# A change to a kernel

A Trainium2 kernel in raw Bass. Each change is traced through the code before it is run; then its result is given, and at the end why.

## The inputs

From the reference program:

~~~python
D_MODEL = 1024
BATCH = 1
SEQ = 1024
DEPTH = 1
DEC_BATCH = 8
DEC_SEQ = 4
PAST_LEN = 512
PAGE_SIZE = 128
NSA_HEADS = 8
NSA_KV_HEADS = 2
NSA_GROUP = NSA_HEADS // NSA_KV_HEADS
NSA_HEAD_DIM = 64
NSA_WIDTH = NSA_HEADS * NSA_HEAD_DIM
NSA_KV_WIDTH = NSA_KV_HEADS * NSA_HEAD_DIM
CMP_BLOCK = 32
CMP_STRIDE = 16
CMP_HIDDEN = 2 * NSA_HEAD_DIM
SEL_BLOCK = 64
SEL_TOPN = 16
WINDOW = 512
GLA_HEADS = 4
GLA_KEY_WIDTH = D_MODEL // 2
GLA_VAL_WIDTH = D_MODEL
GLA_DK = GLA_KEY_WIDTH // GLA_HEADS
GLA_DV = GLA_VAL_WIDTH // GLA_HEADS
GLA_GATE_RANK = 16
GLA_GATE_TAU = 16.0
GLA_CHUNK = 32
Q_BLOCK = 128
NORM_EPS = 1e-6
NEG_INF = -1e30
TINY = 1e-30
FORCE_BONUS = 1e4
IN_SIZES = (NSA_WIDTH, 6 * NSA_KV_WIDTH, 3 * NSA_HEADS, NSA_WIDTH, GLA_KEY_WIDTH, GLA_KEY_WIDTH, GLA_VAL_WIDTH, GLA_GATE_RANK, GLA_VAL_WIDTH, 2 * D_MODEL)
D_IN = NSA_WIDTH * 2 + 6 * NSA_KV_WIDTH + 3 * NSA_HEADS + 2 * GLA_KEY_WIDTH + 2 * GLA_VAL_WIDTH + GLA_GATE_RANK + 2 * D_MODEL
~~~

The reference program's inputs, by name, type and shape:

~~~text
x_prompt: float32 [1, 1024, 1024]
x_sample: float32 [8, 4, 1024]
cache_k_cmp: float32 [1, 40, 128, 2, 64]
cache_v_cmp: float32 [1, 40, 128, 2, 64]
cache_k_slc: float32 [1, 40, 128, 2, 64]
cache_v_slc: float32 [1, 40, 128, 2, 64]
cache_k_win: float32 [1, 8, 512, 2, 64]
cache_v_win: float32 [1, 8, 512, 2, 64]
state_gla: float32 [1, 8, 4, 128, 256]
page_table: int32 [8, 4]
norm_g: float32 [1, 1024]
w_in: float32 [1, 1024, 6952]
phi_k_pe: float32 [1, 32, 64]
phi_k_w1: float32 [1, 2048, 128]
phi_k_w2: float32 [1, 128, 64]
phi_v_pe: float32 [1, 32, 64]
phi_v_w1: float32 [1, 2048, 128]
phi_v_w2: float32 [1, 128, 64]
gla_alpha_up: float32 [1, 16, 512]
gla_alpha_b: float32 [1, 512]
gla_norm_g: float32 [1, 256]
w_branch_a: float32 [1, 512, 1024]
w_branch_b: float32 [1, 1024, 1024]
w_out: float32 [1, 1024, 1024]
final_norm_g: float32 [1024]
~~~

## The kernel

This version passes the check below. Parts that the changes do not touch are left out, as marked.

~~~python
from contextlib import ExitStack
import concourse.bass as bass
from concourse import mybir
F32 = mybir.dt.float32
FR = mybir.dt.float32r
I32 = mybir.dt.int32
ALU = mybir.AluOpType
ACT = mybir.ActivationFunctionType
AX = mybir.AxisListType.X
P = 128
D = 1024
KT = D // P
SEQ = 1024
PT = SEQ // P
DB, DS = 8, 4
ST = DB * DS
TILES = PT + 1
TOK = SEQ + ST
NF = TOK // 3
PAST, PAGE, NPAGES, NPOOL = 512, 128, 4, 40
H, G, R, HD = 8, 2, 4, 64
# ... lines 22 to 25 left out
GH, DK, DV = 4, 128, 256
# ... lines 27 to 36 left out
def hybrid_step(nc, a, outs):
# ... lines 38 to 47 left out
    def sem(name):
        if name not in sem_names:
            sem_names[name] = spare.pop() if spare else ctx.enter_context(
                nc.semaphore(name if stage == 0 else f"{name}_{stage}"))
        return sem_names[name]
# ... lines 53 to 63 left out
        def link(ins):
            link_count[name] = link_count.get(name, 0) + 1
            ins.then_inc(s, 1)
            eng.wait_ge(s, link_count[name])
        return link
    with ctx:
        ps = ctx.enter_context(nc.psum_tensor("ps", [P, 8, 512], F32))
        ident = at("ident", [P, P], 0)
# ... lines 72 to 76 left out
        HH = 7232
        hH = at("hH", [P, KT, TOK], HH, FR)
        hL = at("hL", [P, KT, TOK], HH + 33792, FR)
        RING = HH + 67584
# ... lines 81 to 87 left out
        NP = 44
# ... lines 89 to 127 left out
        FIRST = len(tiles)
# ... lines 129 to 139 left out
        class Ring:
            def __init__(self, tiles, raw, wH, wL, nraw, whole):
                self.tiles, self.raw, self.wH, self.wL, self.nraw, self.whole = tiles, raw, wH, wL, nraw, whole
            def load(self, eng, c):
                if c >= self.nraw:
                    eng.wait_ge(sem("w_low"), c - self.nraw + 1)
                self.start(eng, c)
# ... lines 147 to 154 left out
            def high(self, act, c):
                self.loaded(act, c)
                if c >= 2:
                    self.tile_done(act, c - 2)
                    act.wait_ge(sem("w_low"), c - 1)
                n = self.tiles[c].kt * self.tiles[c].m
                nc.scalar.activation(self.wH[:, c % 2, 0:n], self.raw[:, c % self.nraw, 0:n], ACT.Copy)\
                    .then_inc(sem("w_high"), 1)
# ... lines 163 to 174 left out
            def products(self, c, n, bank, xH, xL, k0=0, k1=KT):
                t = self.tiles[c]
                for k in range(k0, min(k1, t.kt)):
                    for i, (w, x) in enumerate(((self.wH, xH), (self.wH, xL), (self.wL, xH))):
                        mm = nc.tensor.matmul(ps[0:t.m, bank, 0:NF], w[:, c % 2, t.m * k:t.m * k + t.m],
                                              x[:, k, NF * n:NF * n + NF], start=(k == 0 and i == 0),
                                              stop=(k == t.kt - 1 and i == 2))
                return mm
        ring = Ring(tiles, raw, wH, wL, 3, FIRST)
# ... lines 184 to 190 left out
        NSTG = 5
# ... lines 192 to 213 left out
        NU = 3 * NP
# ... lines 215 to 224 left out
        def slot_stored(eng, u):
            if u >= NSTG:
                eng.wait_ge(sem(f"p_stored{u % NSTG}"), 16 * (u // NSTG))
# ... lines 228 to 231 left out
        def pe_units(pe, count=1):
            for u in units("pe", count):
# ... lines 234 to 238 left out
                ring.products(c, n, bank, hH, hL).then_inc(sem("u_done"), 1)
        def act_units(act, count=1):
            for u in units("act", count):
# ... lines 242 to 245 left out
                nc.scalar.activation(stg[:, u % NSTG, :], ps[:, bank, 0:NF], func,
                                     scale=DK ** -0.5 if t.kind == "gq" else 1.0).then_inc(sem("f_act"), 1)
                if n == 2 and c + 2 < NT:
                    ring.high(act, c + 2)
        def dve_units(dve, count=1):
            for u in units("dve", count):
                c, n, t, bank = unit_of(u)
                if t.kind in ("za", "zb"):
                    dve.wait_ge(sem("f_act"), u + 1)
                    z, x = stg[:, u % NSTG, :], ps[:, bank, 0:NF]
# ... lines 256 to 261 left out
                if n == 2 and c + 2 < NT:
                    ring.low(dve, c + 2)
        def sp_units(sp, count=1):
            for u in units("sp", count):
                c, n, t, bank = unit_of(u)
                if n == 0 and c + 3 < NT:
                    ring.load(sp, c + 3)
                unit_out(sp, u)
                sp.dma_start(p_spill[c - FIRST][:, NF * n:NF * n + NF], stg[:, u % NSTG, :])\
# ... lines 271 to 277 stand in the diff
            @block.tensor
            def _(pe):
                def turn_x(t):
# ... lines 281 to 287 stand in the diff
                                                 x_all[0:n, t, P * k:P * k + P], ident[0:n, 0:n])
                    mm.then_inc(sem("xT_done"), 1)
                def tile(c):
# ... lines 291 to 294 left out
                    for n in range(3):
                        mm = ring.products(c, n, 3 * (c % 2) + n, hH, hL)
                        if n < 2:
                            for t in keys_turned(c)[n:n + 1]:
# ... lines 299 to 322 stand in the diff
                    n = rows_of(t)
                    if t == 0:
# ... lines 325 to 328 left out
                    for j in range(6):
                        mm = nc.tensor.transpose(ps[0:n, 6 + j // 4, P * (j % 4):P * (j % 4) + P],
                                                 fm_tile(j)[:, P * t:P * t + n], ident[:, :])
                    mm.then_inc(sem("tok_done"), 1)
                def turn_gates():
                    for t in range(TILES):
                        n = rows_of(t)
                        mm = nc.tensor.transpose(ps[0:n, 7, 24 * t:24 * t + 24], gaT[0:24, P * t:P * t + n],
                                                 ident[0:24, 0:24])
# ... lines 338 to 347 left out
            def _(pool):
# ... lines 349 to 357 left out
                pool.dma_start(pt_all, a["page_table"].rearrange("b g -> (b g)").unsqueeze(0)
                               .to_broadcast([P, DB * NPAGES])).then_inc(sem("table"), 16)
                pool.memset(ssq, 1.0).then_inc(sem("consts"), 1)
                for m in (ident, tri):
                    pool.memset(m[:, :], 0.0 if m is ident else 1.0).then_inc(sem("consts0"), 1)
# ... lines 363 to 384 left out
            def _(dve):
                link = linker(dve, "dve_link")
                def variance(i):
                    t0, t1 = norm_groups[i]
                    dve.wait_ge(sem("squares"), t1)
                    link(nc.vector.tensor_scalar(rstd[:, t0:t1], ssq[:, t0:t1], 1.0 / D, EPS, ALU.mult, ALU.add))
                    dve.sem_inc(sem("var_ready"), 1)
                def normed(i):
                    t0, t1 = norm_groups[i]
                    dve.wait_ge(sem("sd_ready"), i + 1)
                    link(nc.vector.reciprocal(rstd[:, t0:t1], ssq[:, t0:t1]))
                    if i == 0:
                        dve.wait_ge(sem("ng_loaded"), 16)
                    for t in range(t0, t1):
                        n = rows_of(t)
                        nc.vector.scalar_tensor_tensor(out=x_all[0:n, t, :], in0=x_all[0:n, t, :],
                                                       scalar=rstd[0:n, t:t + 1], in1=ngb[0:n, :],
                                                       op0=ALU.mult, op1=ALU.mult).then_inc(sem("xn_ready"), 1)
                def low_of_h(t):
# ... lines 404 to 407 left out
                    nc.vector.tensor_tensor(hL[:, :, c], ps[:, b:b + 2, :].rearrange("p b (k c) -> p (b k) c", c=P)
                                            [:, :, 0:n], hH[:, :, c].bitcast(F32), ALU.subtract)\
                        .then_inc(sem("h_low"), 1)
                variance(0)
                normed(0)
                variance(1)
                normed(1)
                low_of_h(0)
                ring.low(dve, 0)
                low_of_h(1)
# ... lines 418 to 432 stand in the diff
                dve.wait_ge(sem("pbase"), 4)
                for q in range(NPAGES):
# ... lines 435 to 438 left out
                    link(nc.vector.tensor_tensor(idx[rr, :], idx[rr, :], pbase[rr, :].to_broadcast([32, DB]), ALU.add))
                dve.sem_inc(sem("idx_ready"), 1)
                for c in range(FIRST):
# ... lines 442 to 445 left out
                    ring.low(dve, c + 2)
# ... lines 447 to 449 left out
            def _(act):
                def squares(i):
                    for t in range(*norm_groups[i]):
                        n = rows_of(t)
                        act.wait_ge(sem(f"x_loaded{t}"), 16)
                        if t >= 1:
                            act.wait_ge(sem("squares"), t)
                        nc.scalar.activation(junk1[0:n, 0:D], x_all[0:n, t, :], ACT.Square,
                                             accum_out=ssq[0:n, t:t + 1]).then_inc(sem("squares"), 1)
                def root(i):
                    t0, t1 = norm_groups[i]
                    act.wait_ge(sem("var_ready"), i + 1)
                    act.wait_ge(sem("squares"), t1)
                    nc.scalar.activation(ssq[:, t0:t1], rstd[:, t0:t1], ACT.Sqrt).then_inc(sem("sd_ready"), 1)
                def high_of_h(t):
# ... lines 465 to 467 left out
                    nc.scalar.activation(hH[:, :, P * t:P * t + n],
# ... lines 469 to 471 left out
                squares(0)
                root(0)
                squares(1)
                root(1)
                high_of_h(0)
                ring.high(act, 0)
                high_of_h(1)
# ... lines 479 to 493 stand in the diff
                for c in range(FIRST):
                    for t in keys_turned(c):
# ... lines 496 to 498 left out
                    ring.high(act, c + 2)
# ... lines 500 to 510 left out
                nc.scalar.activation(gate[0:ST, PT, :], ps[0:ST, 7, 24 * PT:24 * PT + 24], ACT.Sigmoid)\
# ... lines 512 to 514 left out
            def _(sp):
# ... lines 516 to 523 left out
                ring.load(sp, 0)
                load_x(3)
                load_x(4)
                ring.load(sp, 1)
# ... lines 528 to 563 left out
        cleared = retire("w1_loaded")
# ... lines 565 to 573 left out
        with nc.Block() as block:
            @block.tensor
            def _(pe):
# ... lines 577 to 588 left out
                def hidden(st):
                    kv, half = divmod(st, 2)
# ... lines 591 to 654 left out
            def _(pool):
                pool.memset(kc[:, :, :, :], 0.0).then_inc(sem("kc_zero"), 1)
                for s in cleared:
                    pool.sem_clear(s)
# ... lines 659 to 689 left out
            def _(dve):
                link = linker(dve, "dve_link")
                prompt, batches = regroup(nc.vector.tensor_copy, 0, "dve")
                def silu(st):
                    kv, half = divmod(st, 2)
# ... lines 695 to 755 left out
            def _(act):
                copy = lambda dst, src: nc.scalar.activation(dst, src, ACT.Copy)
                prompt, batches = regroup(copy, 1, "act")
                def activations(st):
                    kv, half = divmod(st, 2)
# ... lines 761 to 786 left out
            def _(sp):
                for kv in range(2):
                    sp.dma_start(w2[:, kv, :], a[("phi_k_w2", "phi_v_w2")[kv]][0]).then_inc(sem("w2_loaded"), 16)
                sp.wait_ge(sem("gate_spilled"), 16 * DB)
# ... lines 791 to 797 left out
        cleared = retire()
# ... lines 799 to 815 left out
        ZU = [(0, 2), (1, 2)] + [(gp, br) for gp in range(2) for br in range(2)]
        PU = [(gp, br) for gp, br in ZU if br < 2]
        def fetch_pages(eng, n, which, dst):
# ... lines 819 to 821 left out
            elif n >= 2:
                eng.wait_ge(sem("z_av"), ZU.index(PU[n - 2]) + 1)
# ... lines 824 to 849 left out
        with nc.Block() as block:
            @block.tensor
            def _(pe):
# ... lines 853 to 909 left out
                def values(n, m, c, w):
# ... lines 911 to 920 left out
                    for k in range(w):
                        first = c + k == 0
                        last = m == last_cut(n) and k == w - 1
# ... lines 924 to 955 left out
            def _(pool):
                link = linker(pool, "pool_link")
                for s in cleared:
                    pool.sem_clear(s)
# ... lines 960 to 994 left out
            def _(dve):
# ... lines 996 to 1039 left out
                def score(n, m, c, w):
# ... lines 1041 to 1107 left out
            def _(act):
                copy = lambda dst, src: nc.scalar.activation(dst, src, ACT.Copy)
# ... lines 1110 to 1114 left out
                def cmp_copy(i):
# ... lines 1116 to 1118 left out
                    copy(pPT[:, i % 2, 0, :], ps[:, 4 + i % 2, :]).then_inc(sem("cmp_pT"), 1)
# ... lines 1120 to 1146 left out
                def copies(n, m, c, w):
# ... lines 1148 to 1150 left out
                    copy(pPT[:, m % NPT, 0, 0:P * w], ps[:, 4, 0:P * w]).then_inc(sem("pT_act"), 1)
                    if c == 0 and closes(n - 1):
                        spread((n - 1) // 4)
                def spread(j):
# ... lines 1155 to 1157 left out
                    copy(tmp[:, j % 2, :], ps[:, 4, :]).then_inc(sem("w_copied"), 1)
# ... lines 1159 to 1177 left out
        cleared = retire()
        kp = [at("kp0", [P, 4, 512], RING), at("kp1", [P, 4, 512], HH)]
        vp = at("vp", [P, 2, 4, 512], HH + 8192)
# ... lines 1181 to 1192 left out
        def copy_keys(act, u):
            u2 = PU.index(ZU[u])
            for b in range(NB):
                act.wait_ge(sem("kpT_done"), NB * u2 + b + 1)
                if b == 0 and u2 >= 2:
                    act.wait_ge(sem("z_qk"), u - 1)
                nc.scalar.activation(kpT[:, u2 % 2, b, :], ps[:, 4 + b % 2, :], ACT.Copy).then_inc(sem("kpT_copied"), 1)
# ... lines 1200 to 1223 left out
        S = at("S", [P, 3, DV], 150592)
# ... lines 1225 to 1227 left out
        zero = at("zero", [P, 512], 192736, FR)
        gjunk = at("gjunk", [P, DV], 194784)
        Km = at("Km", [P, 2, P], 195808)
        gss, grs = small[:, 64:100], small[:, 100:136]
# ... lines 1232 to 1235 left out
        oN = at("oN", [ST, 512], 186048)
# ... lines 1237 to 1261 left out
        mring = Ring(merges, m_raw, m_wH, m_wL, 2, 2 * KT)
# ... lines 1263 to 1280 left out
        def load_item(eng, i):
            before = [j for j in range(i) if slots[j] == slots[i]]
            if before:
                consumed(eng, before[-1])
            eng.dma_start(zt[slots[i]][:, :], spill_of(*items[i])).then_inc(sem(f"zt_loaded{slots[i]}"), 16)
# ... lines 1286 to 1336 left out
        def minus_abs(dve, h):
            dve.wait_ge(sem("zl_copied"), h + 1)
            nc.vector.scalar_tensor_tensor(out=ls[:, :], in0=zl[:, :], scalar=-1.0, in1=zl[:, :],
                                           op0=ALU.mult, op1=ALU.min).then_inc(sem("minus_abs"), 1)
        def log_sigmoid(dve, link, h):
            dve.wait_ge(sem("log1p_ready"), h + 1)
            link(nc.vector.scalar_tensor_tensor(out=zl[:, :], in0=zl[:, :], scalar=0.0, in1=ls[:, :],
                                                op0=ALU.min, op1=ALU.subtract))
        def sums(dve, h):
            if h == 0:
                dve.wait_ge(sem("g_reset"), 1)
            if h >= 1:
                dve.wait_ge(sem("from_act"), 3 * h)
            nc.vector.tensor_tensor_scan(bsum[:, :], reset[:, :], zl[:, :], 0.0, ALU.mult, ALU.add)\
                .then_inc(sem("to_act"), 1)
# ... lines 1352 to 1357 left out
        def queries(dve, link, h):
            dve.wait_ge(sem("from_act"), 3 * h + 1)
            dve.wait_ge(sem("qk_loaded"), 32 * (h + 1))
            link(tt(qd[h % 2][:, :], rq[:, 0, :], eb[:, :], ALU.mult))
            link(nc.vector.tensor_copy(ebs[:, h % 2, :], eb[:, SEQ:TOK]))
        def keys(dve, link, h):
            dve.wait_ge(sem("from_act"), 3 * h + 2)
            link(tt(kt[h % 2][:, :], rq[:, 1, :], ls[:, :], ALU.mult))
# ... lines 1366 to 1386 left out
        def tail_sums(h):
            i = h % 2
            scaled(W4[i][:, :, :].rearrange("p t (c i) -> p t c i", c=4), kt[i], h, 0, 12, 4).then_inc(sem("tails_ready"), 1)
        def inputs(h):
            i = h % 2
            scaled(by_chunk(qi[i]), qd[i], h, 0, 0, 4).then_inc(sem("qi_ready"), 1)
        def gates_out(act, h):
# ... lines 1394 to 1404 left out
        def log1p(act, h):
            act.wait_ge(sem("minus_abs"), h + 1)
            nc.scalar.activation(ls[:, :], ls[:, :], ACT.Exp).then_inc(sem("act_link"), 1)
            act.wait_ge(sem("act_link"), h + 1)
            nc.scalar.activation(ls[:, :], ls[:, :], ACT.Ln, bias=1.0).then_inc(sem("log1p_ready"), 1)
# ... lines 1410 to 1431 left out
        def load_qk(sp, h):
            if h >= 1:
                sp.wait_ge(sem("raw_read"), h)
            for j, kind in enumerate(("gq", "gk")):
                sp.dma_start(rq[:, j, :], spill_of(kind, h)).then_inc(sem("qk_loaded"), 16)
        with nc.Block() as block:
            @block.tensor
            def _(pe):
                def turn_pages(u):
# ... lines 1441 to 1452 left out
                def scores(u):
# ... lines 1454 to 1459 left out
                    for b in range(NB):
# ... lines 1461 to 1464 left out
                        else:
                            nc.tensor.matmul(ps[rows, 0, 0:PAST], q, kpT[:, u2 % 2, b, :], start=True, stop=True)
                            mm = nc.tensor.matmul(ps[rows, 1, 0:ST], q, kT[:, br, SEQ:TOK], start=True, stop=True)
                    mm.then_inc(sem("z_qk"), 1)
                def turn_probs(u):
                    gp, br = ZU[u]
# ... lines 1471 to 1474 left out
                    if br == 2:
                        mm = nc.tensor.transpose(ps[0:NCS, 7, 0:P], zP[:, u % 2, 0:NCS], ident[:, :])
                    else:
                        for j in range(4):
                            nc.tensor.transpose(ps[:, 7, P * j:P * j + P], zP[:, u % 2, P * j:P * j + P], ident[:, :])
                        mm = nc.tensor.transpose(ps[0:ST, 6, 2 * P:3 * P], zP[:, u % 2, PAST:NK], ident[:, :])
                    mm.then_inc(sem("zPT_done"), 1)
                def values(u):
                    gp, br = ZU[u]
# ... lines 1484 to 1489 left out
                    else:
                        u2 = PU.index(ZU[u])
                        pe.wait_ge(sem(f"vp_loaded{u2 % 2}"), 16 * NB * (u2 // 2 + 1))
                        for j in range(5):
                            for b in range(NB):
                                rows = slice(32 * b, 32 * b + 32)
                                if j < 4:
                                    mm = nc.tensor.matmul(ps[rows, 6, 0:P], zPT[:, j, rows],
                                                          vp[:, u2 % 2, b, P * j:P * j + P], start=(j == 0), stop=False)
                                else:
                                    mm = nc.tensor.matmul(ps[rows, 6, 0:P], zPT[0:ST, 4, rows],
# ... lines 1501 to 1510 stand in the diff
                        scores(u + 1)
                    values(u)
# ... lines 1513 to 1516 left out
                    elif u == 1:
                        turn_v(pe, 0, 2)
# ... lines 1519 to 1525 stand in the diff
                gates(pe, 2)
            @block.gpsimd
            def _(pool):
# ... lines 1529 to 1531 left out
                link(nc.gpsimd.iota(zx[:, PAST:NK].rearrange("p (b t) -> p b t", t=DS), pattern=[[0, DB], [-1, DS]],
# ... lines 1533 to 1545 left out
                    link(nc.gpsimd.tensor_tensor(zbias[:, gp, 1, :], zbias[:, gp, 0, :], zm[:, :], ALU.add))
                    pool.sem_inc(sem("z_bias"), 1)
# ... lines 1548 to 1560 stand in the diff
                link(nc.gpsimd.affine_select(out=tris[:, :].rearrange("p (b t) -> p b t", t=DS),
                                             in_=tris[:, :].rearrange("p (b t) -> p b t", t=DS), compare_op=ALU.is_ge,
                                             fill=0.0, base=0, pattern=[[-DS, DB], [0, DS]], channel_multiplier=1))
# ... lines 1564 to 1571 stand in the diff
                link(nc.vector.memset(orow[:, :, :], 0.0))
                def score(u):
                    gp, br = ZU[u]
                    nk = NCS if br == 2 else NK
                    dve.wait_ge(sem("z_qk"), u + 1)
                    if u >= 2:
                        dve.wait_ge(sem("z_probs"), u - 1)
                        dve.wait_ge(sem("z_bias"), u - 1)
                    nc.vector.tensor_tensor_reduce(
                        zS[:, u % 2, 0:nk], ps[:, 0:2, :].rearrange("p a c -> p (a c)")[:, 0:nk],
                        zcb if br == 2 else zbias[:, gp, br, :], 1.0, 3e38, ALU.add, ALU.min, zmin[u % 2])\
                        .then_inc(sem("z_scored"), 1)
                def copy_probs(u):
                    br = ZU[u][1]
                    dve.wait_ge(sem("zPT_done"), u + 1)
                    if u >= 1:
                        dve.wait_ge(sem("z_av"), u)
                    if br == 2:
                        nc.vector.tensor_copy(zPT[0:NCS, 0, :], ps[0:NCS, 7, 0:P]).then_inc(sem("zPT_copied"), 1)
                    else:
                        link(nc.vector.tensor_copy(zPT[:, 0:4, :].rearrange("p j c -> p (j c)"), ps[:, 7, :]))
                        nc.vector.tensor_copy(zPT[0:ST, 4, :], ps[0:ST, 6, 2 * P:3 * P]).then_inc(sem("zPT_copied"), 1)
                def output(u):
                    gp, br = ZU[u]
# ... lines 1596 to 1604 left out
                                                        in1=orow[:, gp, :], op0=ALU.mult, op1=ALU.add))
                    nc.vector.scalar_tensor_tensor(out=orow[:, gp, :], in0=ps[:, 6, HD:P], scalar=w1,
# ... lines 1607 to 1647 stand in the diff
                copy = lambda dst, src: nc.scalar.activation(dst, src, ACT.Copy)
                def probs(u):
                    br = ZU[u][1]
# ... lines 1651 to 1653 left out
                        act.wait_ge(sem("zPT_done"), u - 1)
                        act.wait_ge(sem("z_out"), u - 1)
# ... lines 1656 to 1680 stand in the diff
                sp.dma_start(aup[32:48, :], a["gla_alpha_up"][0]).then_inc(sem("aup_loaded"), 16)
                for n in range(NSTG):
                    sp.wait_ge(sem(f"p_stored{n}"), 16 * ((NU - n + NSTG - 1) // NSTG))
                load_v(sp, 0)
                fetch_pages(sp, 1, "k", kp[1][:, :, :])
                load_qk(sp, 0)
                fetch_pages(sp, 1, "v", vp[:, 1, :, :])
                sp.dma_start(o_spill[:, R - 1, :], oTn[:, R - 1, :]).then_inc(sem("o_spilled"), 16)
                fetch_pages(sp, 3, "k", kp[1][:, :, :])
                fetch_pages(sp, 3, "v", vp[:, 1, :, :])
# ... lines 1691 to 1693 left out
                for gp in range(2):
                    sp.wait_ge(sem("z_out"), max(u for u, unit in enumerate(ZU) if unit[0] == gp) + 1)
                    sp.dma_start(orow_spill[NB * gp:NB * gp + NB].rearrange("b x t d -> (b x t) d"), orow[:, gp, :])\
                        .then_inc(sem("orow_spilled"), 16)
        spare.extend(cleared)
        cleared = retire("zl_part", "zl_copied", "minus_abs", "log1p_ready", "to_act", "from_act", "act_link", "raw_read",
                         "elem_done", "tails_ready", "qi_ready", "g_done", "gv_done", "gv_copied", "v_loaded", "qk_loaded")
        with nc.Block() as block:
            @block.tensor
            def _(pe):
# ... lines 1704 to 1718 left out
                def core(h):
                    i = h % 2
# ... lines 1721 to 1728 stand in the diff
                            mm = diagonal_products(h, t)
                        mm.then_inc(sem("at_done"), 1)
                    pe.wait_ge(sem("tails_ready"), h + 1)
                    pe.wait_ge(sem("sS_ready"), DB * h)
                    for t in range(PT):
                        mm = nc.tensor.transpose(ps[:, 2 + t // 4, P * (t % 4):P * (t % 4) + P], W4[i][:, t, :], ident[:, :])
# ... lines 1735 to 1742 left out
                    pe.wait_ge(sem("k4_copied"), 2 * h + 2)
                    for t in range(3):
# ... lines 1745 to 1750 stand in the diff
                        elif h >= 1:
                            pe.wait_ge(sem("go_copied"), ncore * h)
# ... lines 1753 to 1758 left out
                        mm.then_inc(sem("go_done"), 1)
                        if t + 3 < PT:
# ... lines 1761 to 1772 stand in the diff
                    pe.wait_ge(sem("S_ready"), PT * (h + 1))
                    for x in range(4):
                        nc.tensor.matmul(ps[32 * x:32 * x + ST, 3, 0:P], kt[i][:, SEQ:TOK], ident[:, :], start=True, stop=True)
                    nc.tensor.matmul(ps[0:ST, 3, 2 * P:2 * P + ST], ki[i][:, SEQ:TOK], qd[i][:, SEQ:TOK],
# ... lines 1777 to 1780 left out
                    for q in range(2):
# ... lines 1782 to 1786 left out
                        for x in range(4):
                            b = 4 * q + x
                            mm = nc.tensor.matmul(ps[32 * x:32 * x + DS, 6, c], ATs[:, DS * b:DS * b + DS],
                                                  vh[i][0:ST, PT, :], start=False, stop=True)
                    mm.then_inc(sem("go_done"), 1)
                    pe.wait_ge(sem("go_copied"), ncore * h + PT)
                    for q in range(2):
                        for x in range(4):
                            rows = slice(32 * x, 32 * x + ST)
                            mm = nc.tensor.matmul(ps[:, (3, 4, 5, 7)[x], DV * q:DV * q + DV], Km[rows, q, :], vh[i][rows, PT, :],
                                                  start=True, stop=True)
                    mm.then_inc(sem("su_done"), 1)
# ... lines 1799 to 1828 left out
                pe.wait_ge(sem("sS_ready"), DB * GH)
# ... lines 1830 to 1834 left out
                def out_products(t, half, bank, ks):
                    n = rows_of(t)
                    for k in ks:
                        tok = slice(P * t, P * t + n)
                        for i, (m, w) in enumerate(((mixH[:, k, tok], woH), (mixH[:, k, tok], woL), (mixL[k][:, tok], woH))):
                            mm = nc.tensor.matmul(ps[0:n, bank, :], m, w[half][:, k, :],
# ... lines 1841 to 1855 left out
                for n, t in enumerate(order):
# ... lines 1857 to 1860 left out
                    if n == TILES - 1:
                        mm.then_inc(sem("y_half"), 1)
# ... lines 1863 to 1870 stand in the diff
                    pool.wait_ge(sem(f"oF_loaded{r}"), 16)
                    nc.gpsimd.tensor_tensor(oF[:, r, 0:SEQ], oF[:, r, 0:SEQ], zaF[:, r, 0:SEQ], ALU.mult)\
                        .then_inc(sem("o_gated"), 1)
                def o_rest(r):
                    pool.wait_ge(sem("o_high"), r + 1)
                    nc.gpsimd.tensor_tensor(oL[:, r, :], oF[:, r, :], oH[:, r, :].bitcast(F32), ALU.subtract)\
                        .then_inc(sem("o_low"), 1)
                def normed(h):
                    pool.wait_ge(sem("g_rstd"), 1 if h + 1 < GH else 2)
                    nc.gpsimd.tensor_tensor(ogv[:, 0:PT, h, :], ogv[:, 0:PT, h, :],
# ... lines 1881 to 1891 stand in the diff
            def _(dve):
# ... lines 1893 to 1912 left out
                def sample(h):
# ... lines 1914 to 1916 left out
                    tt(ATs[:, :], ps[0:ST, 3, 2 * P:2 * P + ST], tris[:, :], ALU.mult).then_inc(sem("sA_ready"), 1)
                def sample_states(h):
                    dve.wait_ge(sem("su_done"), h + 1)
                    for b in range(DB):
                        nc.vector.scalar_tensor_tensor(out=S0[:, b, :], in0=S0[:, b, :],
                                                       scalar=ebs[:, h % 2, DS * b + DS - 1:DS * b + DS],
                                                       in1=ps[:, (3, 4, 5, 7)[b % 4], DV * (b // 4):DV * (b // 4) + DV],
                                                       op0=ALU.mult, op1=ALU.add).then_inc(sem("sS_ready"), 1)
                def variance(i):
                    part = norm_parts[i]
                    link(nc.vector.tensor_scalar(part(grv), part(gsv), 1.0 / DV, EPS, ALU.mult, ALU.add))
                    dve.sem_inc(sem("g_var"), 1)
# ... lines 1929 to 1932 left out
                def gate_samples():
                    dve.wait_ge(sem("zaF_loaded"), 16)
                    dve.wait_ge(sem("oS_done"), 1)
                    for r in range(R):
                        nc.vector.tensor_tensor(oF[:, r, SEQ:TOK], ps[:, 1, ST * r:ST * r + ST], zaF[:, r, SEQ:TOK],
                                                ALU.mult).then_inc(sem("oS_gated"), 1)
# ... lines 1939 to 1944 stand in the diff
                    if next1:
                        queries(dve, link, h + 1)
                    masked(h, 1)
                    if next1:
                        keys(dve, link, h + 1)
# ... lines 1950 to 1952 left out
                    if next2:
                        minus_abs(dve, h + 2)
# ... lines 1955 to 1968 stand in the diff
                    state(h, 5)
                    if not next1:
                        mring.low(dve, 0)
                    state(h, 6)
                    if next2:
                        sums(dve, h + 2)
                    elif not next1:
                        mring.low(dve, 1)
                    state(h, 7)
                    sample(h)
                    if next2:
# ... lines 1980 to 1990 stand in the diff
                    z = z_of("zb", f)
# ... lines 1992 to 2002 left out
                variance(1)
                for c in range(KT):
                    if c == 5:
                        dve.wait_ge(sem("sgla_stored"), 8 * DB * GH)
# ... lines 2007 to 2013 left out
                    if c == 0:
                        inverse_sd(1)
                        dve.wait_ge(sem("g_squares"), variance_after[1])
                        variance(2)
                        inverse_sd(2)
                        dve.wait_ge(sem("g_rstd"), 3)
                        nc.vector.tensor_tensor(ogv[0:ST, PT, :, :], ogv[0:ST, PT, :, :],
                                                grv[0:ST, PT, :].unsqueeze(2).to_broadcast([ST, GH, DV]), ALU.mult)\
                            .then_inc(sem("sample_normed"), 1)
                        dve.wait_ge(sem("og_moved"), 16 * DB * GH)
# ... lines 2024 to 2079 left out
                for n in range(TILES):
                    y_add(n)
# ... lines 2082 to 2088 stand in the diff
                        .then_inc(sem("k4_copied"), 1)
                squares = 0
                def square(h, t):
                    nonlocal squares
                    n = rows_of(t)
                    if squares >= 1:
                        act.wait_ge(sem("g_squares"), squares)
                    nc.scalar.activation(gjunk[0:n, :], og[0:n, t, DV * h:DV * h + DV], ACT.Square,
                                         accum_out=gss[0:n, GH * t + h:GH * t + h + 1]).then_inc(sem("g_squares"), 1)
                    squares += 1
                def output(h, t):
                    act.wait_ge(sem("go_done"), ncore * h + t + 1)
                    nc.scalar.activation(og[:, t, DV * h:DV * h + DV], ps[:, 6 + t % 2, 0:DV], ACT.Copy)\
                        .then_inc(sem("go_copied"), 1)
                    if h + 1 < GH:
                        act.wait_ge(sem("go_copied"), ncore * h + t + 1)
                        square(h, t)
# ... lines 2106 to 2109 left out
                def o_high(r):
                    act.wait_ge(sem("o_gated"), r + 1)
                    act.wait_ge(sem("oS_gated"), r + 1)
                    nc.scalar.activation(oH[:, r, :], oF[:, r, :], ACT.Copy).then_inc(sem("o_high"), 1)
# ... lines 2114 to 2116 left out
                def sample_square(h):
                    act.wait_ge(sem("og_moved"), 16 * DB * (h + 1))
                    square(h, PT)
                for h in range(GH):
                    next1, next2 = h + 1 < GH, h + 2 < GH
                    if next1:
# ... lines 2123 to 2127 left out
                    for t in range(PT):
                        output(h, t)
                        if next1 and t < NV:
                            turned(act, h + 1, t)
# ... lines 2132 to 2141 stand in the diff
                        gates_out(act, EARLY)
                    sample_output(h)
# ... lines 2144 to 2149 left out
                for c in range(KT):
# ... lines 2151 to 2153 left out
                    mring.high(act, c + 2)
                for f in range(KT):
                    if f + 2 < KT:
                        mring.high(act, KT + f + 2)
# ... lines 2158 to 2188 left out
            def _(sp):
                def load_state(h):
                    if h >= 1:
                        sp.wait_ge(sem("sgla_stored"), 8 * DB * h)
                    sp.dma_start(S0[:, :, :], a["state_gla"][0, :, h].rearrange("b k v -> k b v")).then_inc(sem("S0_loaded"), 16)
                load_state(0)
                for h in range(GH):
# ... lines 2196 to 2198 left out
                    if h == 0:
                        sp.wait_ge(sem("orow_spilled"), 32)
                        for b in range(DB):
                            for g in range(G):
                                sp.dma_start(oN[DS * b:DS * b + DS, :].rearrange("t (r g d) -> t g r d", r=R, g=G)[:, g],
                                             orow_spill[b, R * g:R * g + R].rearrange("r t d -> t r d"))\
                                    .then_inc(sem("oN_loaded"), 16)
# ... lines 2206 to 2217 left out
                    sp.wait_ge(sem("go_copied"), ncore * (h + 1))
                    for b in range(DB):
# ... lines 2220 to 2230 stand in the diff
                        load_item(sp, 2)
                        mring.load(sp, 2)
                    for b in range(0, DB, 2):
                        sp.wait_ge(sem("sS_ready"), DB * h + b + 2)
                        sp.dma_start(s_gla[0, b:b + 2, h].rearrange("b k v -> k b v"), S0[:, b:b + 2, :])\
# ... lines 2236 to 2241 stand in the diff
                    while loads < c:
                        mring.load(sp, loads)
                        loads += 1
                for i in range(3, len(items)):
                    load_item(sp, i)
# ... lines 2247 to 2249 left out
                    elif kind == "mb":
# ... lines 2251 to 2285 left out
                sp.wait_ge(sem("sgla_stored"), 8 * DB * GH)
# ... lines 2287 to 2308 left out
~~~

## The check

Each version is built for the chip and then run in the instruction-level simulator with its race detector on. The run must end, and the outputs must be finite and agree with the reference within bounds. A version can fail by a data race, a semaphore race, a deadlock, NaN or inf, wrong values, a read of memory that it has not written, or a refusal by the build. The simulator fills memory that was never written with NaN and refuses most reads of bytes that still belong to an earlier tile.

## Change 1, to the kernel above

~~~diff
--- before.py
+++ after.py
@@ -271,7 +271,7 @@
                     .then_inc(sem(f"p_stored{u % NSTG}"), 16)
         norm_groups = ((0, 1), (1, 3), (3, 5), (5, 7), (7, TILES))
         def x_bank(t):
-            return 4 if t % 2 == 1 and t < 6 else 6
+            return 6 - 2 * (t % 2)
         def keys_turned(c):
             return range(TILES)[2 * (c - NKEY):2 * (c - NKEY) + 2] if c >= NKEY else range(0)
         with nc.Block() as block:
@@ -281,7 +281,7 @@
                     n = rows_of(t)
                     pe.wait_ge(sem("xn_ready"), t + 1)
                     if t >= 2:
-                        pe.wait_ge(sem("h_low"), t - 1 if t < 7 else t)
+                        pe.wait_ge(sem("h_low"), t - 1)
                     b = x_bank(t)
                     for k in range(KT):
                         mm = nc.tensor.transpose(ps[:, b + k // 4, P * (k % 4):P * (k % 4) + n],
@@ -299,24 +299,27 @@
                                 turn_keys(t)
                     mm.then_inc(sem("f_done"), 1)
                 def first_tiles():
+                    half = KT // 2
                     for t in range(3):
                         turn_x(t)
                     pe.wait_ge(sem("w_low"), 1)
                     pe.wait_ge(sem("h_low"), 3)
-                    ring.products(0, 0, 0, hH, hL)
+                    ring.products(0, 0, 0, hH, hL, 0, half)
                     turn_x(3)
                     turn_x(4)
+                    ring.products(0, 0, 0, hH, hL, half, KT)
+                    turn_x(5)
                     pe.wait_ge(sem("w_low"), 2)
-                    ring.products(1, 0, 3, hH, hL)
-                    turn_x(5)
+                    ring.products(1, 0, 3, hH, hL, 0, half)
+                    turn_x(6)
+                    ring.products(1, 0, 3, hH, hL, half, KT)
+                    turn_x(7)
                     pe.wait_ge(sem("h_low"), 6)
-                    ring.products(0, 1, 1, hH, hL)
-                    turn_x(6)
-                    ring.products(1, 1, 4, hH, hL, 0, KT // 2)
-                    turn_x(7)
-                    ring.products(1, 1, 4, hH, hL, KT // 2, KT)
+                    ring.products(0, 1, 1, hH, hL, 0, half)
                     turn_x(8)
+                    ring.products(0, 1, 1, hH, hL, half, KT)
                     pe.wait_ge(sem("h_low"), TILES)
+                    ring.products(1, 1, 4, hH, hL)
                     ring.products(0, 2, 2, hH, hL).then_inc(sem("f_done"), 1)
                     ring.products(1, 2, 5, hH, hL).then_inc(sem("f_done"), 1)
                 def turn_keys(t):
@@ -418,15 +421,15 @@
                 variance(2)
                 low_of_h(2)
                 normed(2)
+                variance(3)
                 ring.low(dve, 1)
+                normed(3)
                 low_of_h(3)
-                variance(3)
+                variance(4)
                 low_of_h(4)
-                normed(3)
+                normed(4)
                 low_of_h(5)
-                variance(4)
                 low_of_h(6)
-                normed(4)
                 low_of_h(7)
                 low_of_h(8)
                 dve.wait_ge(sem("table"), 16)
@@ -479,15 +482,15 @@
                 squares(2)
                 high_of_h(2)
                 root(2)
+                squares(3)
+                root(3)
                 ring.high(act, 1)
                 high_of_h(3)
-                squares(3)
+                squares(4)
+                root(4)
                 high_of_h(4)
-                root(3)
                 high_of_h(5)
-                squares(4)
                 high_of_h(6)
-                root(4)
                 high_of_h(7)
                 high_of_h(8)
                 act.wait_ge(sem("qscales"), H)
@@ -1501,10 +1504,11 @@
                                                           vtok[0:ST, PT, P * br:P * br + P], start=False, stop=True)
                     mm.then_inc(sem("z_av"), 1)
                 scores(0)
+                turn_pages(2)
                 pe.wait_ge(sem("aup_loaded"), 16)
                 gates(pe, 0)
                 for u in range(len(ZU)):
-                    if u + 1 < len(ZU):
+                    if 2 <= u < len(ZU) - 1:
                         turn_pages(u + 1)
                     turn_probs(u)
                     if u + 1 < len(ZU):
@@ -1519,7 +1523,6 @@
                         turn_v(pe, 0, 3)
                     elif u == 2:
                         turn_v(pe, 0, 4)
-                    elif u == 3:
                         pe.wait_ge(sem("gv_copied"), NV)
                         gates(pe, 1)
                 pe.wait_ge(sem("zl_copied"), 2)
@@ -1548,13 +1551,12 @@
                 selected_bias(0)
                 link(nc.gpsimd.tensor_scalar(zm[:, :], zx[:, :], float(WIN), BIG, ALU.is_ge, ALU.mult))
                 window_bias(0)
-                fetch_pages(pool, 0, "v", vp[:, 0, :, :])
                 link(nc.gpsimd.memset(reset[:, :], 1.0))
                 link(nc.gpsimd.memset(reset[:, 0:SEQ:CH], 0.0))
                 link(nc.gpsimd.memset(reset[:, SEQ:TOK:DS], 0.0))
                 pool.sem_inc(sem("g_reset"), 1)
-                for s in cleared:
-                    pool.sem_clear(s)
+                fetch_pages(pool, 0, "v", vp[:, 0, :, :])
+                fetch_pages(pool, 2, "k", kp[0][:, :, :])
                 nc.gpsimd.memset(dec[:, :, :, :], 1.0).then_inc(sem("g_ones"), 1)
                 nc.gpsimd.tensor_copy(tris[:, :], tri[0:ST, 0:ST]).then_inc(sem("g_ones"), 1)
                 pool.wait_ge(sem("g_ones"), 2)
@@ -1564,8 +1566,13 @@
                 pool.sem_inc(sem("g_masks"), 1)
                 selected_bias(1)
                 window_bias(1)
-                fetch_pages(pool, 2, "k", kp[0][:, :, :])
                 fetch_pages(pool, 2, "v", vp[:, 0, :, :])
+                for s in cleared:
+                    pool.sem_clear(s)
+                for n in range(2):
+                    pool.wait_ge(sem(f"p_stored{n}"), 16 * ((NU - n + NSTG - 1) // NSTG))
+                link(nc.gpsimd.memset(zero[:, :].bitcast(F32), 0.0))
+                link(nc.gpsimd.memset(gss, 1.0))
             @block.vector
             def _(dve):
                 link = linker(dve, "dve_link")
@@ -1607,41 +1614,38 @@
                                                    in1=orow[:, gp, :], op0=ALU.mult, op1=ALU.add)\
                         .then_inc(sem("z_out"), 1)
                     dve.wait_ge(sem("z_out"), u + 1)
-                copy = nc.vector.tensor_copy
                 score(0)
                 copy_probs(0)
                 score(1)
                 output(0)
                 minus_abs(dve, 0)
                 copy_probs(1)
+                score(2)
+                output(1)
                 log_sigmoid(dve, link, 0)
                 sums(dve, 0)
-                score(2)
-                output(1)
                 tails(dve, link, 0)
                 copy_probs(2)
                 score(3)
                 output(2)
-                queries(dve, link, 0)
-                keys(dve, link, 0)
+                minus_abs(dve, 1)
                 copy_probs(3)
                 score(4)
                 output(3)
+                queries(dve, link, 0)
+                keys(dve, link, 0)
+                copy_probs(4)
+                score(5)
+                output(4)
+                log_sigmoid(dve, link, 1)
+                copy_probs(5)
+                sums(dve, 1)
+                output(5)
                 inverses(dve, 0)
                 spans(dve, link, 0)
                 for n in range(NSTG):
                     dve.wait_ge(sem(f"p_stored{n}"), 16 * ((NU - n + NSTG - 1) // NSTG))
                 later_queries(link, 0)
-                copy_probs(4)
-                score(5)
-                output(4)
-                minus_abs(dve, 1)
-                tail_sums(0)
-                inputs(0)
-                copy_probs(5)
-                output(5)
-                log_sigmoid(dve, link, 1)
-                sums(dve, 1)
                 tails(dve, link, 1)
             @block.scalar
             def _(act):
@@ -1656,25 +1660,25 @@
                     nc.scalar.activation(zP[:, u % 2, 0:nk], zS[:, u % 2, 0:nk], ACT.Exp, bias=zmin[u % 2], scale=-1.0,
                                          accum_out=zsum[u % 2]).then_inc(sem("z_probs"), 1)
                 probs(0)
+                copy_keys(act, 2)
                 gates_out(act, 0)
                 probs(1)
-                log1p(act, 0)
                 turned(act, 0, 0)
                 turned(act, 0, 1)
-                copy_keys(act, 2)
+                log1p(act, 0)
                 probs(2)
+                copy_keys(act, 3)
                 turned(act, 0, 2)
                 turned(act, 0, 3)
                 exps(act, 0)
-                copy_keys(act, 3)
                 probs(3)
                 turned(act, 0, 4)
+                gates_out(act, 1)
                 copy_keys(act, 4)
+                log1p(act, 1)
                 probs(4)
-                gates_out(act, 1)
                 copy_keys(act, 5)
                 probs(5)
-                log1p(act, 1)
                 gates_out(act, 2)
             @block.sync
             def _(sp):
@@ -1721,8 +1725,6 @@
                     last = h + 1 == GH
                     pe.wait_ge(sem("elem_done"), h + 1)
                     pe.wait_ge(sem("zl_copied"), EARLY if h == 0 else GH)
-                    if h == 0:
-                        pe.wait_ge(sem("zero_ready"), 1)
                     for j in range(2):
                         nc.tensor.matmul(ps[:, j, :], zero[:, 0:P], zero[:, :], start=True, stop=False)
                         for t in range(4 * j, 4 * j + 4):
@@ -1745,6 +1747,12 @@
                         update(t)
                     pe.wait_ge(sem("at_copied"), 2 * h + 2)
                     pe.wait_ge(sem("qi_ready"), h + 1)
+                    if last:
+                        pe.wait_ge(sem("oN_loaded"), 32 * DB)
+                        for r in range(R):
+                            mm = nc.tensor.transpose(ps[:, 1, ST * r:ST * r + ST], oN[:, P * r:P * r + P],
+                                                     ident[0:ST, 0:ST])
+                        mm.then_inc(sem("oS_done"), 1)
                     for t in range(PT):
                         if t >= 2:
                             pe.wait_ge(sem("go_copied"), ncore * h + t - 1)
@@ -1761,12 +1769,6 @@
                             update(t + 3)
                         if not last and t < NV:
                             turn_v(pe, h + 1, t)
-                        if last and t == 2:
-                            pe.wait_ge(sem("oN_loaded"), 32 * DB)
-                            for r in range(R):
-                                mm = nc.tensor.transpose(ps[:, 1, ST * r:ST * r + ST], oN[:, P * r:P * r + P],
-                                                         ident[0:ST, 0:ST])
-                            mm.then_inc(sem("oS_done"), 1)
                     if h == 0:
                         pe.wait_ge(sem("gv_copied"), NV * 2)
                         gates(pe, EARLY)
@@ -1863,8 +1865,6 @@
                     out_products(t, 1, pairs[n % 4][1], range(KT)).then_inc(sem("y_done"), 1)
             @block.gpsimd
             def _(pool):
-                nc.gpsimd.memset(zero[:, :].bitcast(F32), 0.0).then_inc(sem("zero_ready"), 1)
-                pool.memset(gss, 1.0).then_inc(sem("gss_ones"), 1)
                 for s in cleared:
                     pool.sem_clear(s)
                 def gated(r):
@@ -1881,11 +1881,10 @@
                                             grv[:, 0:PT, h].unsqueeze(2).to_broadcast([P, PT, DV]), ALU.mult)\
                         .then_inc(sem("og_normed"), 1)
                 pool.wait_ge(sem("zaF_loaded"), 16)
-                gated(0)
-                for r in range(1, R):
+                for r in range(R):
                     gated(r)
-                    o_rest(r - 1)
-                o_rest(R - 1)
+                for r in range(R):
+                    o_rest(r)
                 for h in range(GH):
                     normed(h)
             @block.vector
@@ -1939,6 +1938,8 @@
                 own = bass.AP(ident[:, :].tensor, ident[:, :].offset, [ident[:, :].ap[0], [16, 2], [36, 4], [1, DS]])
                 link(nc.vector.tensor_reduce(bmt4[:, :, :], own, AX, ALU.add))
                 link(nc.vector.tensor_reduce(bmt[:, :], bmt4[:, :, :], AX, ALU.add))
+                tail_sums(0)
+                inputs(0)
                 for h in range(GH):
                     next1, next2 = h + 1 < GH, h + 2 < GH
                     masked(h, 0)
@@ -1955,14 +1956,14 @@
                     state(h, 1)
                     if next1:
                         inverses(dve, h + 1)
+                    if not next1:
+                        gate_samples()
                     state(h, 2)
                     if next1:
                         spans(dve, link, h + 1)
                     state(h, 3)
                     if next1:
                         later_queries(link, h + 1)
-                    if not next1:
-                        gate_samples()
                     state(h, 4)
                     if next2:
                         log_sigmoid(dve, link, h + 2)
@@ -1980,11 +1981,12 @@
                         tails(dve, link, h + 2)
                     if next1:
                         tail_sums(h + 1)
+                    sample_states(h)
+                    if next1:
                         inputs(h + 1)
                     if h + 2 == GH:
                         dve.wait_ge(sem("g_squares"), 8 * (GH - 1) + 1)
                         variance(0)
-                    sample_states(h)
                 variance_after = [8 * GH + GH - 1, 8 * GH + GH]
                 def cut(f):
                     staged(dve, "zb", f)
@@ -2082,7 +2084,6 @@
                     y_finish(n)
             @block.scalar
             def _(act):
-                act.wait_ge(sem("gss_ones"), 1)
                 def tail_keys(h, j):
                     act.wait_ge(sem("w4_done"), 2 * h + j + 1)
                     nc.scalar.activation(kt[h % 2][:, 512 * j:512 * j + 512], ps[:, 2 + j, :], ACT.Copy)\
@@ -2132,10 +2133,10 @@
                         if next2 and t == 1:
                             log1p(act, h + 2)
                         if not next1:
-                            if t < 2:
-                                mring.high(act, t)
-                            elif t >= 4:
-                                o_high(t - 4)
+                            if 1 <= t < 5:
+                                o_high(t - 1)
+                            elif 5 <= t < 7:
+                                mring.high(act, t - 5)
                     if h >= 1:
                         sample_square(h - 1)
                     if h == 0:
@@ -2220,11 +2221,6 @@
                         sp.dma_start(og[DS * b:DS * b + DS, PT, DV * h:DV * h + DV],
                                      ogs[32 * (b % 4):32 * (b % 4) + DS, h % 2, DV * (b // 4):DV * (b // 4) + DV])\
                             .then_inc(sem("og_moved"), 16)
-                    if h + 2 == GH:
-                        sp.wait_ge(sem("su_done"), h + 1)
-                        mring.load(sp, 0)
-                        mring.load(sp, 1)
-                        load_item(sp, 0)
                     if h + 1 == GH:
                         sp.wait_ge(sem("su_done"), GH)
                         load_item(sp, 1)
@@ -2236,6 +2232,10 @@
                             .then_inc(sem("sgla_stored"), 16)
                     if h + 1 < GH:
                         load_state(h + 1)
+                    if h + 2 == GH:
+                        mring.load(sp, 0)
+                        mring.load(sp, 1)
+                        load_item(sp, 0)
                 loads = 3
                 def load_to(c):
                     nonlocal loads
~~~

### Trace

1. Hunks in order.
- `x_bank`: tile 7 moves from banks 6,7 to banks 4,5. `turn_x` now waits `h_low` at `t - 1` for every t.
- `first_tiles`: products split in halves on banks 0, 3 and 1, with turns placed between them.
- DVE and ACT startup: `variance`, `normed`, `squares` and `root` of groups 3 and 4 move earlier.
- Third block PE: `turn_pages(2)` before the loop, `gates(pe, 1)` at u == 2.
- Pool: `fetch_pages` order, the clears moved late, memsets of `zero` and `gss` moved in behind two `p_stored` waits.
- DVE: order of `minus_abs`, `log_sigmoid`, `sums`, `queries`, `keys`, `inverses`, `spans`. `tail_sums(0)` and `inputs(0)` go to the last block.
- ACT: order of `copy_keys`, `gates_out`, `log1p`.
- Last block: `zero_ready` and `gss_ones` removed, the `oN` transposes earlier, pool `gated`/`o_rest` split, `gate_samples` earlier, `sample_states` before `inputs`, `mring.high` later, `o_high` earlier, and the SP merge loads after the state stores.

2. Does tile 7 in banks 4,5 meet the product on bank 4? `turn_x(7)` waits `h_low` at 6, so tile 5, the previous user of those banks, has been read. `turn_x(8)` waits 7, so tile 6 has left banks 6,7. `products(1, 1, 4)` and `products(1, 2, 5)` stand after `h_low >= TILES` = 9, so tile 7 has been read. Early products use banks 0, 3 and 1 only. No overlap is found.

3. Do the early products have their columns? NF is 1056/3 = 352. n = 0 reads tokens 0..351, tiles 0 to 2, under `h_low` 3. n = 1 reads 352..703, tiles 2 to 5, under `h_low` 6. n = 2 runs after 9. The split groups carry `start` only at k = 0 and `stop` only at k = 7, and no other group opens in their bank between the halves. By the Trainium skill's page on PSUM, a first matmul clears only its own bank and quadrants, so the interleaved transposes in other banks leave the group intact.

4. Does startup deadlock? ACT `root(3)` waits `var_ready` 4. DVE `variance(3)` follows `normed(2)`, which needs only `root(2)`. `ring.low(dve, 1)` needs ACT `ring.high(act, 1)`, placed after `root(3)`, and DVE has already issued `variance(3)`. `high_of_h(3)` needs `turn_x(3)` with `xn_ready` 4, given by `normed(2)`. `variance(4)` needs nine squares, and `squares(4)` follows `high_of_h(3)`. `normed(4)` needs `root(4)`, which stands before `high_of_h(4)`. `turn_x(7)` needs `xn_ready` 8 from `normed(4)` and `h_low` 6 from `low_of_h(5)`. The chain advances.

5. Third block PE. ZU has two br = 2 units, then PU = ZU[2:]. The turns now are 2 before the loop, then 3, 4, 5 at u = 2, 3, 4, so each paged unit is turned once. ACT `copy_keys(act, 2)` follows `probs(0)`, which needs only `scores(0)` and `score(0)`, so the wait on bank reuse can be met. `gates(pe, 1)` at u = 2 waits `gv_copied` NV. The last `turned(act, 0, 4)` follows `probs(3)`, which needs `scores(3)`, issued at u = 2 before the wait. That closes too. The banks of `gates` are in left-out lines.

6. Pool. The `p_stored` targets are the same expression SP waits for. The clears touch names retired before this block, and `spare.extend(cleared)` comes afterwards. Whether `zero` at 192736..194784 meets only stage slots 0 and 1 depends on the left-out address of `stg`, and whether columns 64 to 99 of `small` are idle is also unseen. Neither decides anything here.

7. DVE, the gate chain. The buffers `ls[:, :]` and `zl[:, :]` have no index by head. Who uses `ls` in the printed lines?
- `minus_abs(h)` writes it after `zl_copied` h + 1.
- ACT `log1p(h)` overwrites it twice (Exp, Ln) after `minus_abs` h + 1.
- `log_sigmoid(h)` reads it.
- `keys(h)` reads it: `tt(kt[h % 2][:, :], rq[:, 1, :], ls[:, :], ALU.mult)`, after `from_act` 3h + 2.

So head 0's `ls` must live until `keys(0)`. The old order had `keys(dve, link, 0)` before `minus_abs(dve, 1)`. The new order is `output(2)`, `minus_abs(dve, 1)`, `copy_probs(3)`, `score(4)`, `output(3)`, `queries(dve, link, 0)`, `keys(dve, link, 0)`.

8. Does a wait hold `minus_abs(1)` back until head 0 is finished? It waits only `zl_copied` 2, given by `gates_out(act, 1)`, now right after `turned(act, 0, 4)` and ahead of `copy_keys(act, 4)`. That does not depend on `keys(0)`: DVE cannot reach `keys(0)` before it has issued `minus_abs(1)`. So `ls` holds -|z| of head 1, or something later, when `keys(0)` reads it. The values for head 0's decayed keys are lost on every schedule.

9. Is ACT's write ordered with that read? ACT runs `gates_out(1)`, `copy_keys(act, 4)`, `log1p(act, 1)`. The last waits only `minus_abs` 2 and then writes `ls` by Exp and Ln, raising `log1p_ready` to 2. DVE before `keys(0)` waits `zPT_done` 4, `z_qk` 5, `z_probs` 4, `z_bias` 3, `z_av` 4, `from_act` 2 and `qk_loaded` 32. The latest of these on ACT's side is `z_qk` 5, which needs `copy_keys(4)`, still ahead of `log1p(1)`. `z_probs` 5 would come behind `log1p(1)`, but it is required first by `turn_probs(4)`, after this point. `log1p_ready` 2 is waited for only in `log_sigmoid(dve, link, 1)`, two units later. In the other direction, `log1p(1)` has no wait on any link or output of `keys(0)`. The engines are independent streams joined only by semaphores, as the Trainium skill's architecture overview says. So ACT's writes and DVE's read of `ls` are unordered.

10. Could a deadlock come first? `log_sigmoid(0)` waits `log1p_ready` 1, and ACT reaches `log1p(act, 0)` after `turned(0, 0)` and `turned(0, 1)`, fed by PE at u = 0 or 1. `sums(1)` waits `from_act` 3, given by `exps(act, 0)`. No cycle appears. `sums(1)` now rewrites `bsum` before `inverses(0)` and `spans(0)`, whose bodies are left out.

11. Last block, briefly. The `zero` and `gss` memsets now lie in the previous block, so the removed waits go with them. `oS_done` is given before the `go` loop, and `gate_samples` after `state(h, 2)` finds it. `mring.high(0)` at t = 5 needs `go_done` for t = 5, whose states DVE has issued before `mring.low(dve, 0)`. `sample_states(h)` now runs before `inputs(h+1)`, and `su_done` does not need the next `qi`. Nothing here precedes the fault of steps 7 to 9.

12. Weighing: `ls` of head 0 is overwritten before `keys(0)` uses it. ACT's `log1p(1)` and DVE's `keys(0)` touch it with nothing between them, so the race detector should report this during the third block, before any output can be compared. The wrong values would follow behind it. The forecast is a data race on `ls`.

Verdict before the run: it fails with a data race (chance of passing: 4 in 100).

### Result

The version failed with a data race.

~~~text
RaceCondition: Single-core race (core 0)
READ(ls_10814) without proper synchronization with prior op WRITE(ls_10814) which is Activation instruction #590, but this READ is only synchronized with Activation instructions through #588.
Prior Instruction I-11609 : ACT Activation wait:S[act_link_3]>=2 out=[dt.float32@ls_10814_set:[[1056, 128], [1, 1056]]] in=[dt.float32@ls_10814_set:[[1056, 128], [1, 1056]], 1, 1, 0] func=ActivationFunctionType.Ln  update:S[log1p_ready_3]++1
Current Instruction I-11458 : DVE TensorTensor wait:S[from_act_3]>=2 out=[dt.float32@kt0_10827_set:[[1056, 128], [1, 1056]]] in=[dt.float32@rq_10819_set+1056:[[2112, 128], [1, 1056]], dt.float32@ls_10814_set:[[1056, 128], [1, 1056]]] op=AluOpType.mult  update:S[dve_link_3]++1
~~~

## Trying a fix

Steps 7 to 9 found it: I-11609 is the `Ln` of `log1p(act, 1)`, instruction #590; I-11458 is `keys(dve, link, 0)`, whose `from_act` wait covers ACT only through #588. The repair must put `keys(0)` ahead of `minus_abs(dve, 1)`, the gate of `log1p(1)`.

~~~diff
--- before.py
+++ after.py
@@ -1629,5 +1629,4 @@
                 score(3)
                 output(2)
-                minus_abs(dve, 1)
                 copy_probs(3)
                 score(4)
@@ -1635,4 +1634,5 @@
                 queries(dve, link, 0)
                 keys(dve, link, 0)
+                minus_abs(dve, 1)
                 copy_probs(4)
                 score(5)
~~~

The link in `keys(0)` completes its read before `minus_abs(1)`, and ACT's Exp and Ln wait for that. ACT now stands at `log1p(1)` until `output(3)`, whose `copy_keys(4)` and `probs(3)` are already issued, so no cycle appears. The risk is a hidden fault: `sums(1)` still rewrites `bsum` before the unprinted `inverses(0)` and `spans(0)`, and the memset of `zero` rests on an unprinted stage address. Passing is somewhat likelier than not. Chance of passing: 60 in 100.

The patched version passed the check.

The run confirms that `keys(0)` before `minus_abs(1)` removes the race; the patched version was not run on a chip. The patch cures the fault with one line moved. It gives up the early start of head 1's -|z|, and `log1p(act, 1)` and the `probs(4)` behind it on ACT now wait until `keys(0)` is done. The doubts about `bsum` and `zero` raised no error, though no run tested those hunks alone. The try names the wrong wait for the cover through #588. `from_act` 2 comes from `exps(act, 0)`, which stands well before `copy_keys(act, 4)` on ACT. #588 is the last copy of `copy_keys(act, 4)`, just before the `Exp` and `Ln` of `log1p(act, 1)`, and DVE learns of it through `z_qk` 5 in `score(4)`; the wait in `scores` that joins the two is in left-out lines. The try also ends ACT's wait at `output(3)`; it lasts until `minus_abs(dve, 1)`, which follows `keys(0)`.

## Why change 1 failed

The deciding rule comes from the code: a single buffer must keep head 0's value until its last reader. In the kernel before the change, `keys(0)` stood ahead of `minus_abs(1)` and `link` waited for it, so `minus_abs` 2 also told ACT that the read was complete. A chip would be harmed: `minus_abs(1)` destroys head 0's value on every schedule, even without the race (not run on a chip).

The trace in hindsight. Steps 7 to 9 decided it and hold on the shared buffer, its early overwrite and the missing order. Step 9 says `log1p_ready` 2 is waited for "two units later"; `keys(0)` follows `output(3)` and `log_sigmoid(1)` follows `output(4)`, so it is one unit later. Step 1 says `turn_x` waits `t - 1` "for every t"; the line is guarded by `if t >= 2`. Steps 1, 5 and 12 call the block with `turn_pages` and `keys(0)` the third; it is under the fourth `with nc.Block() as block:`, which does not touch the verdict. Step 11 puts `gate_samples` after `state(h, 2)`; the diff puts it after `state(h, 1)` and before `state(h, 2)`, which does not touch the verdict. In step 9, `z_av` 4, `z_probs` 4 and the claim on `turn_probs(4)` rest on left-out lines. The patched version passed, so the doubts of steps 5, 6 and 10 brought no failure in the simulator: the `gates` banks, the address of `stg`, the idle columns of `small`, and `bsum` rewritten before `inverses(0)` and `spans(0)`.

To carry over. When work of the next head is moved earlier in a software pipeline, check every buffer that the old and the new head share, whether it has no head index or an index such as `h % 2` that comes round again. Its last read for the old head must be complete before the first write for the new one, and a writer on another engine needs a semaphore wait that carries this order.
